# A change to a kernel

A Trainium2 kernel in raw Bass. Each change is traced through the code before it is run; then its result is given, and at the end why.

## The inputs

From the reference program:

~~~python
D_MODEL = 1024
BATCH = 1
SEQ = 256
DEPTH = 2
CHUNK = 64
N_A = DEPTH // 2
N_B = DEPTH - N_A
HGRN_EXPAND = 128
HGRN_HEADS = D_MODEL // 128
HGRN_FDIM = HGRN_HEADS * HGRN_EXPAND
HGRN_VDIM = D_MODEL // HGRN_HEADS
DIFF_HEADS = D_MODEL // 128
DIFF_HEAD_DIM = D_MODEL // DIFF_HEADS // 2
Q_BLOCK = 128
REL_BUCKETS = 32
REL_MAX_DIST = 128
D_FF = 4 * D_MODEL
EPS = 1e-6
NEG_INF = -1e30
DEPTH_2 = 1
PLE_DIM = 256
MIX_WIDTH = D_MODEL
ATTN_WIDTH = MIX_WIDTH // 2
CONV_WIDTH = MIX_WIDTH - ATTN_WIDTH
V_DIM = 64
NOPE_DIM = 64
ROPE_DIM = 32
N_ATTN_HEADS = ATTN_WIDTH // V_DIM
Q_RANK = D_MODEL // 4
KV_RANK = D_MODEL // 4
N_CONV_GROUPS = 8
CONV_K = 3
IN_COLS = Q_RANK + KV_RANK + ROPE_DIM + 3 * CONV_WIDTH
D_FF_2 = ((8 * D_MODEL // 3 + 255) // 256) * 256
ROPE_THETA = 10000.0
_drawn_inputs = setup_inputs
def setup_inputs(seed=0):
    out = dict(first_inputs(seed))
    for name, value in second_inputs(seed + 1).items():
        if name != "x":
            out[name + "_2"] = value
    return out
def setup_inputs(seed=0):
    import zlib
    import numpy as np
    out = dict(_drawn_inputs(seed))
    spreads = {}
    factors = {'b_norm_pre': 3.206,
     'q_norm_2': 8.0,
     'kv_norm_2': 3.491,
     'attn_group_norm_2': 3.529,
     'conv_group_norm_2': 3.605,
     'ffn_post_norm_2': 3.006,
     'ple_norm_2': 4.9}
    for name, (base, spread) in spreads.items():
        noise = np.random.default_rng([zlib.crc32(name.encode()), seed]).standard_normal(out[name].shape)
        drawn = base * np.exp(spread * noise) if base else spread * noise
        out[name] = __import__('jax').numpy.asarray(drawn.astype(out[name].dtype))
    for name, factor in factors.items():
        out[name] = (out[name] * factor).astype(out[name].dtype)
    return out
~~~

## The kernel

This version passes the check below. Parts that the changes do not touch are left out, as marked.

~~~python
import math
from contextlib import ExitStack
import numpy as np
import concourse.bass as bass
from concourse import mybir
F32 = mybir.dt.float32
F32R = mybir.dt.float32r
I32 = mybir.dt.int32
U32 = mybir.dt.uint32
ALU = mybir.AluOpType
ACT = mybir.ActivationFunctionType
AX = mybir.AxisListType
P = 128
D = 1024
S = 256
KT = D // P
FF = 4 * D
FF2 = 2816
HEADS = 8
CHUNK = 64
AH = 8
NOPE, ROPE, VD = 64, 32, 64
# ... lines 23 to 25 left out
EPS = 1e-6
# ... lines 27 to 33 left out
T_PICK = T_CAUSAL + P
T_LEVEL = T_PICK + 2 * P
# ... lines 36 to 40 left out
TABLE_COLS = T_BUCKET + REL
# ... lines 42 to 57 left out
    half = ROPE // 2
# ... lines 59 to 76 left out
V_ATT, V_CNV, V_Q, V_KV2, V_GATE, V_SUBLN = 104, 108, 112, 114, 116, 117
N_VEC = 118
# ... lines 79 to 81 left out
V_A_PRE = N_VEC + N_VEC2
# ... lines 83 to 91 left out
DIRECT_LAST = {"a_out": "a_post", "down0": "m0_post", "b_out": "b_post", "down1": "m1_post", "out2": "mix_post",
               "down2": "f_post", "pg": None}
UNIT0, PAIR0, COPY0 = {}, {}, {}
_u = _p = _c = 0
for _name, _per, _pairs in STREAM:
    UNIT0[_name], PAIR0[_name], COPY0[_name] = _u, _p, _c
# ... lines 98 to 100 left out
N_UNITS = _u
# ... lines 102 to 109 left out
POSTS = [x for x in DIRECT_LAST.values() if x is not None]
# ... lines 111 to 125 left out
XS_LIST = [("x", 4), ("hgrn", 4), ("m0", 8), ("kv", 8), ("b", 4), ("attn", 4), ("m1", 8), ("mix", 8),
           ("cq", 1), ("ckv", 1), ("p", 1), ("conv", 2), ("att", 2), ("f", 8), ("last", 8)]
XS0, XN0 = {}, {}
_s = _n = 0
for _name, _pairs in XS_LIST:
    XS0[_name], XN0[_name] = _s, _n
# ... lines 132 to 137 stand in the diff
OH_BANK = ((2, 3), (2, 7))
def unit_bank_of(n):
# ... lines 140 to 142 left out
MIX_UNITS = ["c0", "x0", "b0", "c1", "x1", "b1"]
MIX_BANK = {"cq": 2, "ckv": 3, "kr": 7, "c0": 0, "x0": 2, "b0": 2, "c1": 0, "x1": 2, "b1": 0}
UQ_BANK = (1, 5, 6, 3)
# ... lines 146 to 152 stand in the diff
GROUP_COL = [0, 4, 6, 8, 12, 14]
SCORE_BANK, TURN_BANK, VALUE_BANK = (5, 6), 7, (1, 3)
def layered_kernel(nc, a, out):
    ctx = ExitStack()
    with ctx:
# ... lines 158 to 170 left out
        xs = sb("xs", [P, KT, 2 * S], F32R)
        mo = sb("mo", [P, KT, S])
        sq = sb("sq", [P, KT, S])
        tmp = sb("tmp", [P, 2, 2, S])
        ms = sb("ms", [P, S])
# ... lines 176 to 182 left out
        table = sb("table", [P, TABLE_COLS])
        vec = sb("vec", [P, N_VEC + N_VEC2 + KT])
        vrow_pre = sb("vrow_pre", [KT, P])
# ... lines 186 to 247 left out
        epsmix = over("epsmix", [P, S], F32, 8 * K8 + 7168)
# ... lines 249 to 252 left out
        ple = over("ple", [P, KT, S], F32, 10 * K8)
        rowbuf = over("rowbuf", [P, 2, D], F32, 0)
        ps = ctx.enter_context(nc.psum_tensor("ps", [P, 8, 512], F32))
        NS, B5, B6, B7 = 4, 5, 6, 7
        rel_dram = nc.dram_tensor("rel_rows", [16, REL], F32, kind="Internal").ap()
        def sem(name):
            return ctx.enter_context(nc.semaphore(name))
# ... lines 260 to 262 left out
        w_used = sem("w_used")
        small_ready = sem("small_ready")
        pair_copied = sem("pair_copied")
        pair_summed = sem("pair_summed")
        sq_ready = sem("sq_ready")
        sq_used = sem("sq_used")
        eps_ready = sem("eps_ready")
        sq_added = sem("sq_added")
        ms_ready = sem("ms_ready")
# ... lines 272 to 274 left out
        h_first = sem("h_first")
        xn_ready = sem("xn_ready")
        xs_hi = sem("xs_hi")
# ... lines 278 to 285 stand in the diff
        spread = sem("spread")
# ... lines 287 to 290 left out
        x_turned = sem("x_turned")
# ... lines 292 to 307 left out
        fold_ready, tail_done = sem("fold_ready"), sem("tail_done")
# ... lines 309 to 315 left out
        z_act, z_dve = sem("z_act"), sem("z_dve")
# ... lines 317 to 323 left out
        diag_ready, att_turned = sem("diag_ready"), sem("att_turned")
# ... lines 325 to 331 stand in the diff
        ones = table[:, T_ONES:T_ONES + P]
        def wait_tile(e, r, t):
            e.wait_ge(h_tile, KT * r + (t + 1 if t < 4 else (t // 2 + 1) * 2))
# ... lines 335 to 348 left out
        def _(sp):
            xrow = mo[:, :, :].rearrange("p a b -> p (a b)").rearrange("p (m n) -> p m n", m=2)
# ... lines 351 to 357 stand in the diff
                g0 = 2 * (u0 + j) + part
                s = g0 % SLOTS
                turn = g0 // SLOTS + reg * (stepu // 2)
                wait(sp, lo_ready, SLOTS * turn - SLOTS + s + 1)
# ... lines 362 to 364 left out
                sp.dma_start(dst, src).then_inc(raw_in[s], 16)
# ... lines 366 to 429 left out
            def down2(i):
                for half in range(2):
                    for j in range(3):
                        for part in range(2):
                            nk = min(4, FF2 // P - 8 * j - 4 * part)
                            load("down2", (6, i), 3 * half + j, part,
                                 rows(a["w_down_2"][0], (8 * j + 4 * part) * P, nk, 256 * (2 * i + half), 256),
# ... lines 437 to 448 stand in the diff
            def quantum(s, kt0, nk, last_kt, x, kind, pset, kk0=0, tiles=(0, 1)):
                hi, lo = w_hi[:, s, :].rearrange("p (k n) -> p k n", k=4), w_lo[:, s, :].rearrange("p (k n) -> p k n", k=4)
                for kk in range(kk0, kk0 + nk):
                    kt = kt0 + kk
                    first, last = kt == 0, kt == last_kt
                    for n in tiles:
                        bank = 2 * pset + n
# ... lines 456 to 505 left out
            def first_two_by_tile(name, x, waits, after):
                u, p = UNIT0[name], PAIR0[name]
                pe.wait_ge(pair_summed, p)
                for k in range(KT):
                    for b in range(2):
                        if k % 4 == 0:
                            pe.wait_ge(lo_ready, 2 * (u + b) + k // 4 + 1)
                        if b == 0:
                            waits(k, 1)
                        o = quantum((2 * (u + b) + k // 4) % SLOTS, 4 * (k // 4), 1, KT - 1, x, "feat", (p + b) % 2, kk0=k % 4)
                        if b == 0 and k in (3, 7):
                            o.then_inc(w_used, 1)
                        elif (b, k) == (1, 7):
# ... lines 519 to 526 stand in the diff
                        if n == 1:
                            o.then_inc(w_used, 1)
# ... lines 529 to 535 stand in the diff
                    peel = pairs // body_pairs
                u0, p0 = UNIT0[name], PAIR0[name]
                def body(i):
                    if two and isinstance(i, int) and i == 0:
                        if name in BY_TILE_FIRST:
                            first_two_by_tile(name, x, waits, after)
                        else:
                            first_two(name, x, waits, after)
                        return
                    for b in range(body_pairs):
                        pr = i * body_pairs + b + p0
                        pset = (p0 + b) % 2
                        wait(pe, pair_summed, pr - 1)
# ... lines 549 to 561 stand in the diff
                                s = slot_of(u0, du, part)
                                wait(pe, lo_ready, 2 * u + part + 1)
                                kt0 = 8 * j + 4 * part
                                nk = min(4, last_kt + 1 - kt0)
                                if waits is not None:
                                    waits(kt0, nk)
                                quantum(s, kt0, nk, last_kt, x, kind, pset).then_inc(w_used, 1)
# ... lines 569 to 571 left out
            def xs_wait(name):
                def w(kt0, nk):
                    pe.wait_ge(xs_ready, XS0[name] + (kt0 + nk if name in BY_TILE else (kt0 + nk) // 2))
                return w
# ... lines 576 to 584 left out
            def sums(name):
                wait(pe, ms_ready, MEAN[name])
                k = (SQ0[name] + 3) % 4
                if name in POSTS:
# ... lines 589 to 591 left out
                    mm(ps[:, NS, 0:S], ones, sq[:, 2 * k + 1, :], start=False, stop=True).then_inc(sq_used, 1)
                elif name in PRE_ADDED:
                    pe.wait_ge(sq_added, ADD0[name] + 3)
                    mm(ps[:, NS, 0:S], ones, sq[:, 2 * k, :], start=True, stop=False)
                    mm(ps[:, NS, 0:S], ones, sq[:, 2 * k + 1, :], start=False, stop=True).then_inc(sq_used, 4)
                else:
                    for j in range(SQ_PAIRS[name]):
                        sum_pair(name, j)
# ... lines 600 to 606 stand in the diff
                    pe.wait_ge(x_in[g // 2], 16)
                for t in range(2):
                    for m in range(2):
# ... lines 610 to 620 stand in the diff
                nc.tensor.transpose(ps[:, B5, N_VEC:N_VEC + N_VEC2], vrow2[:, :], ident[0:N_VEC2, 0:N_VEC2])\
                    .then_inc(vec_turned, 1)
                pe.wait_ge(small_in, 32)
                pe.wait_ge(tab2_in, 16)
                mm(ps[0:16, B6, :], relb[:, :], table[0:32, T_BUCKET:T_BUCKET + REL], start=True, stop=True)\
                    .then_inc(rel_mul, 1)
            pe.wait_ge(pre_ready, 1)
            x_wait = xs_wait("x")
# ... lines 629 to 645 left out
            def step(n):
                quad, k = n // QUAD_STEPS, n % QUAD_STEPS
                bank = NS + n % 3
# ... lines 649 to 676 left out
            def head_outputs(quad):
# ... lines 678 to 680 left out
                for tile in range(2):
                    bank = OH_BANK[quad][tile]
# ... lines 683 to 809 left out
            def narrow(name, part, nk=4, kk0=0):
                u = UNIT0[name]
                pe.wait_ge(lo_ready, 2 * u + part + 1)
                return quantum((2 * u + part) % SLOTS, 4 * part, nk, KT - 1, xs, "one_bank", MIX_BANK[name], kk0)
# ... lines 814 to 825 left out
            for part in range(2):
# ... lines 827 to 829 left out
                for kk in range(4):
                    kt = 4 * part + kk
                    o_ap = ps[:, MIX_BANK["kr"], 0:S]
                    mm(o_ap, khi[:, kk, 0:P], xs[:, kt, 0:S], start=(kt == 0), stop=False)
                    mm(o_ap, khi[:, kk, 0:P], xs[:, kt, S:2 * S], start=False, stop=False)
                    o = mm(o_ap, klo[:, kk, 0:P], xs[:, kt, 0:S], start=False, stop=(kt == KT - 1))
# ... lines 836 to 843 stand in the diff
                mm(o_ap, w_hi[:, s, cols], xk[:, 0:S], start=first, stop=False)
                mm(o_ap, w_hi[:, s, cols], xk[:, S:2 * S], start=False, stop=False)
                return mm(o_ap, w_lo[:, s, cols], xk[:, 0:S], start=False, stop=last)
            pe.wait_ge(xs_ready, XS0["cq"] + 1)
            pe.wait_ge(lo_ready, 2 * UNIT0["uq"] + 2)
            for j in range(4):
                if j == 3:
                    pe.wait_ge(xs_ready, XS0["ckv"] + 1)
                    pe.wait_ge(sq_ready, READY0["ckv"] + 1)
                for n in range(2):
                    for kt in range(2):
                        o = short_tile("uq", kt, slice((2 * j + n) * P, (2 * j + n + 1) * P), UQ_BANK[j], n, 0,
                                       kt == 0, kt == 1)
# ... lines 857 to 891 left out
            def scores2(g):
                qt, heads = GROUPS[g]
                keys, bank = (S if qt else P), SCORE_BANK[g % 2]
# ... lines 895 to 959 left out
                        o = short_tile("ple", kt, slice((2 * j + n) * P, (2 * j + n + 1) * P), PLE_BANK[j], n, 4,
                                       kt == 0 and n == 0, kt == 1 and n == 1)
# ... lines 962 to 1006 left out
            for part in range(2):
                pe.wait_ge(lo_ready, 2 * (u + 2) + part + 1)
                quantum((2 * (u + 2) + part) % SLOTS, 4 * part, 4, KT - 1, xs_m, "feat", p % 2).then_inc(w_used, 1)
            pe.wait_ge(pair_summed, p + 2)
            pe.wait_ge(lo_ready, 2 * (u + 3) + 2)
            split_unit(u + 3, 0, KT - 1, xs_m, "direct", (p + 1) % 2)
            sums("mix_post")
            keep_streaming(9)
            stream("gu", xs, pairs=22, waits=xs_wait("f"), after=lambda: sums("f_pre"), two=True)
# ... lines 1016 to 1029 stand in the diff
            chain = [0]
            def link(ins):
# ... lines 1032 to 1038 stand in the diff
                if unit >= N_UNITS:
                    return
                g0 = 2 * unit + part
                s = g0 % SLOTS
                act.wait_ge(raw_in[s], 16 * (g0 // SLOTS + 1) + reg * (8 * stepu))
                wait(act, w_used, g0 + 1 - SLOTS + reg * (2 * stepu))
                raw, dst = w_raw[:, s, :], w_hi[:, s, :]
                if unit == UNIT0["kr"] and stepu == 0:
                    r = raw[:, 0:4 * ROPE].rearrange("p (k c n) -> p k c n", k=4, c=1)
                    d = dst.rearrange("p (k c n) -> p k c n", k=4, c=8)
                    fn(d[:, :, 0:3, :], r.broadcast_to([P, 4, 3, ROPE]), ACT.Copy)
                    fn(d[:, :, 3, 0:16], r[:, :, 0, 16:32], ACT.Copy)
                    o = fn(d[:, :, 3, 16:32], r[:, :, 0, 0:16], ACT.Copy)
                elif unit == UNIT0["uq"] and stepu == 0:
                    r = raw[:, 0:AH * QD].rearrange("p (h n) -> p h n", h=AH)
                    d = dst.rearrange("p (h n) -> p h n", h=AH)
                    fn(d[:, :, 0:QD], r, ACT.Copy)
                    fn(d[:, :, QD:QD + 16], r[:, :, NOPE + 16:QD], ACT.Copy)
                    o = fn(d[:, :, QD + 16:P], r[:, :, NOPE:NOPE + 16], ACT.Copy)
                elif unit == UNIT0["ukv"] and stepu == 0:
                    r = raw.rearrange("p (h n) -> p h n", h=AH)
                    fn(dst[:, 0:AH * NOPE].rearrange("p (h n) -> p h n", h=AH), r[:, :, 0:NOPE], ACT.Copy)
                    o = fn(dst[:, AH * NOPE:].rearrange("p (h n) -> p h n", h=AH), r[:, :, NOPE:], ACT.Copy)
                else:
                    o = fn(dst, raw, ACT.Copy)
                o.then_inc(hi_ready, 1)
# ... lines 1065 to 1095 left out
            def tail(name, unit, pair):
# ... lines 1097 to 1106 left out
            def root(name):
                wait(act, rstd_ready, ROOT[name])
                act.wait_ge(sq_used, SQ0[name] + SQ_PAIRS[name])
                fn(guess[:, :], ps[:, NS, 0:S], ACT.Ln, scale=1.0 / NORM_WIDTH.get(name, D),
                   bias=0.0 if name in GUARDED else eps_col).then_inc(ln_ready, 1)
                act.wait_ge(ln_ready, ROOT[name] + 1)
                fn(guess[:, :], guess[:, :], ACT.Exp, scale=-0.5).then_inc(guess_ready, 1)
            def high_w(dst, wcol, r, pairs=range(4)):
                for j in pairs:
                    if r is None:
                        act.wait_ge(h_first, j + 1)
                    else:
                        wait_tile(act, r, 2 * j + 1)
                    for t in (2 * j, 2 * j + 1):
                        o = fn(dst[:, t, 0:S], h[:, t, :], ACT.Copy, scale=vec[:, wcol + t:wcol + t + 1])
                    o.then_inc(xs_hi, 1)
            def take_heads(j):
                src = ps[:, B7, :].rearrange("p (a b) -> p a b", a=2)
# ... lines 1125 to 1134 left out
            def residual(name_post, name_pre, r, wcol):
                root(name_post)
                hi(NEXT_UNIT[name_post] + 1, part=1)
                for t in range(KT):
                    wait_tile(act, r, t)
                    fn(xs[:, t, 0:S], h[:, t, :], ACT.Copy,
                       scale=1.0 if wcol is None else vec[:, wcol + t:wcol + t + 1]).then_inc(xs_hi, 1)
                    if t % 2 and name_pre is not None:
                        square(name_pre, t // 2, h[:, t - 1:t + 1, :], None, 0)
            def root_tables():
# ... lines 1145 to 1153 stand in the diff
                u, p = UNIT0[name] + j, PAIR0[name] + j
                hi(u + 2, part=0)
                if copies:
                    copy_second(w_used, 2 * (u + 1), p % 2, p - 1, scale)
# ... lines 1158 to 1164 stand in the diff
            root("x")
            act.wait_ge(lb_sub, 1)
# ... lines 1167 to 1309 left out
            def root_eps(name):
# ... lines 1311 to 1314 left out
                fn(guess[:, :], guess[:, :], ACT.Exp, scale=-0.5).then_inc(guess_ready, 1)
            def narrow_high(name, wcol, t0):
                bank = MIX_BANK[name]
                act.wait_ge(w_used, 2 * (UNIT0[name] + 1))
                for t in range(2):
                    o = fn(xs_s[:, t0 + t, 0:S], ps[:, bank, t * S:(t + 1) * S], ACT.Copy,
                           scale=vec[:, wcol + t:wcol + t + 1])
                o.then_inc(xs_hi, 1)
# ... lines 1323 to 1335 stand in the diff
            fn(cc[:, 0:2, :], ps[:, MIX_BANK["c0"], :].rearrange("p (a t) -> p a t", a=2), ACT.Copy).then_inc(z_act, 1)
            root_eps("ckv")
# ... lines 1338 to 1366 left out
            def square_tok(qt):
                act.wait_ge(o2_ready, 4 + 2 * qt)
                fn(spare[:, :], o_tok[:, qt, :], ACT.Square, accum_out=stat_t[:, 0, qt:qt + 1]).then_inc(o2_squared, 1)
# ... lines 1370 to 1391 left out
            hi(UNIT0["out2"], part=0)
            square_tok(0)
            copy_turned2(5)
# ... lines 1395 to 1413 stand in the diff
                    o = fn(xs_m[:, 4 + 2 * j + t, 0:S], ps[:, B5 + j, t * S:(t + 1) * S], ACT.Copy,
                           scale=vec[:, V_ATT + 2 * j + t:V_ATT + 2 * j + t + 1])
                o.then_inc(xs_hi, 1)
            act.wait_ge(z_act, BY_ACT["ple3"])
# ... lines 1418 to 1426 left out
            def gu_body(i):
                first = isinstance(i, int) and i == 0
                for b in range(2):
# ... lines 1430 to 1438 left out
                    if b == 1:
                        act.wait_ge(u_ready, i + 33)
                        fn(us[:, bass.ds(2 * i, 2), 0:S], mo[:, 4:6, :], ACT.Copy).then_inc(u_hi, 1)
            times(act, 11, gu_body, 1)
            root_tables()
# ... lines 1444 to 1462 stand in the diff
            chain = [0]
            def link(ins):
                chain[0] += 1
                ins.then_inc(dve_chain, 1)
                dve.wait_ge(dve_chain, chain[0])
            def lo(unit, reg=0, stepu=0, part=0):
                if isinstance(reg, int):
                    unit, reg, stepu = unit + reg * stepu, 0, 0
                if unit >= N_UNITS:
                    return
                g0 = 2 * unit + part
                s = g0 % SLOTS
                dve.wait_ge(hi_ready, g0 + 1 + reg * (2 * stepu))
                raw, hi, dst = w_raw[:, s, :], w_hi[:, s, :].bitcast(F32), w_lo[:, s, :]
                def sub(d, x, y):
                    return v.tensor_tensor(d, x, y, ALU.subtract)
                if unit == UNIT0["kr"] and stepu == 0:
                    r = raw[:, 0:4 * ROPE].rearrange("p (k c n) -> p k c n", k=4, c=1)
                    d = dst.rearrange("p (k c n) -> p k c n", k=4, c=8)
                    g = hi.rearrange("p (k c n) -> p k c n", k=4, c=8)
                    sub(d[:, :, 0:3, :], r.broadcast_to([P, 4, 3, ROPE]), g[:, :, 0:3, :])
                    sub(d[:, :, 3, 0:16], r[:, :, 0, 16:32], g[:, :, 3, 0:16])
                    o = sub(d[:, :, 3, 16:32], r[:, :, 0, 0:16], g[:, :, 3, 16:32])
                elif unit == UNIT0["uq"] and stepu == 0:
                    r = raw[:, 0:AH * QD].rearrange("p (h n) -> p h n", h=AH)
                    d = dst.rearrange("p (h n) -> p h n", h=AH)
                    g = hi.rearrange("p (h n) -> p h n", h=AH)
                    sub(d[:, :, 0:QD], r, g[:, :, 0:QD])
                    sub(d[:, :, QD:QD + 16], r[:, :, NOPE + 16:QD], g[:, :, QD:QD + 16])
                    o = sub(d[:, :, QD + 16:P], r[:, :, NOPE:NOPE + 16], g[:, :, QD + 16:P])
                elif unit == UNIT0["ukv"] and stepu == 0:
                    r = raw.rearrange("p (h n) -> p h n", h=AH)
                    n0 = AH * NOPE
                    sub(dst[:, 0:n0].rearrange("p (h n) -> p h n", h=AH), r[:, :, 0:NOPE],
                        hi[:, 0:n0].rearrange("p (h n) -> p h n", h=AH))
                    o = sub(dst[:, n0:].rearrange("p (h n) -> p h n", h=AH), r[:, :, NOPE:],
                            hi[:, n0:].rearrange("p (h n) -> p h n", h=AH))
                else:
                    o = sub(dst, raw, hi)
                o.then_inc(lo_ready, 1)
            def total(pset, dst, rows_=P):
                return v.tensor_tensor(dst, ps[0:rows_, 2 * pset:2 * pset + 2, 0:S], tmp[0:rows_, pset, :, :], ALU.add)
            def one(name, j, dst, take=None):
                u, p = UNIT0[name] + j, PAIR0[name] + j
                lo(u + 2, part=0)
                dve.wait_ge(pair_copied, COPY0[name] + j + 1)
                if take is None:
                    total(p % 2, dst).then_inc(pair_summed, 1)
                else:
                    take(p % 2)
                lo(u + 2, part=1)
# ... lines 1514 to 1572 left out
            def low_w(xname, wcol, dst, j):
                dve.wait_ge(xs_hi, XS0[xname] + j + 1)
                for t in (2 * j, 2 * j + 1):
                    o = v.scalar_tensor_tensor(dst[:, t, S:2 * S], h[:, t, :], vec[:, wcol + t:wcol + t + 1],
                                               dst[:, t, 0:S].bitcast(F32), ALU.mult, ALU.subtract)
                o.then_inc(xs_ready, 1)
            def post(name, wcol, r, xname, wnext=None):
# ... lines 1580 to 1591 left out
                for t in range(4):
                    link(weigh(mo, mo, wcol, t))
                    v.tensor_tensor(h[:, t, :], h[:, t, :], mo[:, t, :], ALU.add).then_inc(h_tile, 1)
                    if t:
                        low_tile(t - 1)
                for t in (4, 6):
                    weigh(mo, mo, wcol, t)
                    link(weigh(mo, mo, wcol, t + 1))
                    v.tensor_tensor(h[:, t:t + 2, :], h[:, t:t + 2, :], mo[:, t:t + 2, :], ALU.add).then_inc(h_tile, 2)
                    if t == 4:
                        low_tile(3)
# ... lines 1603 to 1620 stand in the diff
                dve.wait_ge(vec_turned, 1)
                v.tensor_copy(vec[:, 0:V_A_PRE], ps[:, B5, 0:V_A_PRE]).then_inc(vec_ready, 1)
                dve.wait_ge(vec_ready, 1)
                lbv = vec[:, V_LB:V_LB + 8]
                v.tensor_tensor(small[:, 0:8], lbv, lbv, ALU.subtract).then_inc(lb_sub, 1)
                dve.wait_ge(rel_mul, 1)
                v.tensor_copy(relv[:, :], ps[0:16, B6, :]).then_inc(rel_copied, 1)
                dve.wait_ge(small_in, 32)
# ... lines 1629 to 1645 left out
            def angles():
# ... lines 1647 to 1652 left out
                c1 = 6.28125
# ... lines 1654 to 1664 left out
            def unit_bank(n):
                bank = unit_bank_of(n)
# ... lines 1667 to 1894 left out
            def row_max(c):
# ... lines 1896 to 1898 left out
                src = ps[:, c % 4, :].rearrange("p (m t) -> p m t", m=2)
# ... lines 1900 to 1926 left out
            def ms_eps(name):
                dve.wait_ge(sq_used, SQ0[name] + SQ_PAIRS[name])
                v.scalar_tensor_tensor(ms[:, :], ps[:, NS, 0:S], 1.0 / NORM_WIDTH[name], epsmix[:, :], ALU.mult, ALU.add)\
                    .then_inc(ms_ready, 1)
# ... lines 1931 to 1936 left out
            def narrow_low(name, wcol, t0):
                dve.wait_ge(xs_hi, XS0[name] + 1)
                dve.wait_ge(sq_ready, READY0[name] + 1)
                for t in range(2):
                    o = v.scalar_tensor_tensor(xs_s[:, t0 + t, S:2 * S], ps[:, MIX_BANK[name], t * S:(t + 1) * S],
                                               vec[:, wcol + t:wcol + t + 1], xs_s[:, t0 + t, 0:S].bitcast(F32),
                                               ALU.mult, ALU.subtract)
                o.then_inc(xs_ready, 1)
            def two(t):
# ... lines 1946 to 1948 left out
            hr, sr = slice(NOPE, QD), slice(QD, P)
            lo(UNIT0["kr"], part=0)
# ... lines 1951 to 1961 stand in the diff
            v.tensor_tensor(zr[hr, :], ps[sr, kb, 0:S], sin[sr, :], ALU.mult).then_inc(z_dve, 1)
            dve.wait_ge(z_dve, BY_DVE["kr"])
# ... lines 1964 to 1972 stand in the diff
            lo(UNIT0["x0"], part=0)
            def uq_pair(j):
                if j < 3:
                    dve.wait_ge(small_ready, SHORT[f"uq{j}"])
                else:
                    dve.wait_ge(w_used, 2 * (UNIT0["uq"] + 1))
                v.tensor_tensor(lq[:, 2 * j:2 * j + 2, :], bank2(UQ_BANK[j]), two(qtab), ALU.mult).then_inc(z_dve, 1)
# ... lines 1980 to 1986 left out
            ms_eps("ckv")
# ... lines 1988 to 2009 left out
            def max2(g):
# ... lines 2011 to 2013 left out
                src = ps[:, SCORE_BANK[g % 2], :].rearrange("p (h t) -> p h t", h=n)
# ... lines 2015 to 2017 left out
            def take2(g):
                qt, heads = GROUPS[g]
                n, n0 = len(heads), GROUP_COL[g]
                dve.wait_ge(prob2_ready, g + 1)
                link(v.reciprocal(stat2[:, 3, n0:n0 + n], stat2[:, 2, n0:n0 + n]))
                dve.wait_ge(values2_done, g + 1)
                c = slice(heads[0] * VD, (heads[-1] + 1) * VD)
                v.tensor_tensor(o_tok[:, qt, c].rearrange("p (h d) -> p h d", h=n),
                                ps[:, VALUE_BANK[qt], c].rearrange("p (h d) -> p h d", h=n),
                                stat2[:, 3, n0:n0 + n].rearrange("p (h d) -> p h d", d=1).broadcast_to([P, n, VD]),
                                ALU.mult).then_inc(o2_ready, 1)
# ... lines 2029 to 2066 left out
            lo(UNIT0["ple"], part=1)
            take2(3)
            gate_y(1, "b1")
# ... lines 2070 to 2076 stand in the diff
                for t in (2 * j, 2 * j + 1):
# ... lines 2078 to 2083 stand in the diff
            dve.wait_ge(att_ms, 1)
            lo(UNIT0["out2"], part=1)
            lo(UNIT0["out2"] + 1, part=0)
# ... lines 2087 to 2090 left out
            for qt in range(2):
                v.tensor_scalar(diag[:, qt, :], ident, stat_t[:, 4, qt:qt + 1], None, ALU.mult).then_inc(diag_ready, 1)
# ... lines 2093 to 2115 left out
            u0, p0, c0 = UNIT0["gu"], PAIR0["gu"], COPY0["gu"]
            def gu_body(i):
                first = isinstance(i, int) and i == 0
                for b in range(2):
                    pset = (p0 + b) % 2
# ... lines 2121 to 2137 left out
                    if b == 1:
# ... lines 2139 to 2143 left out
                        v.tensor_tensor(t[:, :, S:2 * S], mo[:, 4:6, :], t[:, :, 0:S].bitcast(F32), ALU.subtract)\
                            .then_inc(us_ready, 1)
# ... lines 2146 to 2163 stand in the diff
            g.memset(eps_col, EPS).then_inc(eps_ready, 1)
            row = 0
            for name, which, n in VEC_ROWS:
                src = a[name] if which is None else a[name][which]
                pool.dma_start(vrow[row:row + n, :], src.rearrange("(a b) -> a b", b=P)).then_inc(vec_in, 16)
                row += n
            pool.dma_start(vrow2[0:12, :], a["conv_w_2"][0].rearrange("k (a b) -> (k a) b", b=P)).then_inc(vec_in, 16)
            pool.dma_start(vrow2[12:20, :], a["a_lb"][0].rearrange("(a b) -> a b", b=P)).then_inc(vec_in, 16)
            pool.dma_start(table[:, T_LEVEL:], a["tables"][:, T_LEVEL:]).then_inc(tab2_in, 16)
# ... lines 2173 to 2269 left out
def kernel(**inputs):
# ... lines 2271 to 2274 left out
    for name in _INS:
        x = np.ascontiguousarray(inputs[name])
        arrays[f"in_{name}"] = x
        aps[name] = nc.dram_tensor(f"in_{name}", x.shape, mybir.dt.from_np(x.dtype), kind="ExternalInput").ap()
    arrays["in_tables"] = shape_tables()
    aps["tables"] = nc.dram_tensor("in_tables", (P, TABLE_COLS), F32, kind="ExternalInput").ap()
# ... lines 2281 to 2284 left out
~~~

## The check

Each version is built for the chip and then run in the instruction-level simulator with its race detector on. The run must end, and the outputs must be finite and agree with the reference within bounds. A version can fail by a data race, a semaphore race, a deadlock, NaN or inf, wrong values, a read of memory that it has not written, or a refusal by the build. The simulator fills memory that was never written with NaN and refuses most reads of bytes that still belong to an earlier tile.

## Change 1, to the kernel above

~~~diff
--- before.py
+++ after.py
@@ -132,6 +132,7 @@
     _s += _pairs
     if _name in ("hgrn", "attn", "p", "conv"):
         _n += _pairs
+LAST_BANK = 2 * ((PAIR0["pg"] + 3) % 2)
 HGRN_QUANTA = 32
 FIRST_STEP, QUAD_STEPS = 9, 9
 F_AT = {b: HEADS * (S - 2 * S // b) for b in (2, 4, 8, 16, 32, 64)}
@@ -146,7 +147,7 @@
 UK_BANK = (0, 1)
 UV_BANK = (7, 3)
 PLE_BANK = (5, 6, 2, 7)
-BY_ACT = {name: n + 1 for n, name in enumerate(["c0", "v0", "v1", "c1", "ple0", "ple1", "ple2", "ple3"])}
+BY_ACT = {name: n + 1 for n, name in enumerate(["c0", "v0", "v1", "c1", "ple2", "ple0", "ple1", "ple3"])}
 BY_DVE = {name: n + 1 for n, name in enumerate(["kr", "uq0", "uq1", "uq2", "uq3", "x0", "uk0", "uk1", "b0", "x1", "b1"])}
 SHORT = {name: n + 1 for n, name in enumerate(["uq0", "uq1", "uq2", "uk0", "uk1", "v0"])}
 GROUPS = [(0, (0, 1, 2, 3)), (1, (0, 1)), (1, (2, 3)), (0, (4, 5, 6, 7)), (1, (4, 5)), (1, (6, 7))]
@@ -278,8 +279,8 @@
         xs_ready = sem("xs_ready")
         act_chain = sem("act_chain")
         dve_chain = sem("dve_chain")
-        tab_in, tab2_in, pre_in, vec_in, small_in, p_in = (
-            sem(n) for n in ("tab_in", "tab2_in", "pre_in", "vec_in", "small_in", "p_in"))
+        ident_in, tab_in, tab2_in, pre_in, vec_in, small_in, p_in = (
+            sem(n) for n in ("ident_in", "tab_in", "tab2_in", "pre_in", "vec_in", "small_in", "p_in"))
         x_in = [sem(f"x_in{i}") for i in range(2)]
         pre_turned, pre_ready = sem("pre_turned"), sem("pre_ready")
         rstd_ready = sem("rstd_ready")
@@ -325,7 +326,8 @@
         p_turned = sem("p_turned")
         pg_sum, pg_sig, pg_mul = sem("pg_sum"), sem("pg_sig"), sem("pg_mul")
         row_turned, out_done = sem("row_turned"), sem("out_done")
-        row_copied = [sem(f"row_copied{m}") for m in range(2)]
+        last_turned, last_taken = sem("last_turned"), sem("last_taken")
+        row_copied = [sem(f"row_copied{m}") for m in range(3)]
         block = ctx.enter_context(nc.Block())
         ident = table[:, T_IDENT:T_IDENT + P]
         eps_col = small[:, 40:41]
@@ -351,7 +353,6 @@
             for i in range(2):
                 c = slice(i * D // 2, (i + 1) * D // 2)
                 sp.dma_start(xrow[:, :, c], a["x"][0].rearrange("(m p) n -> p m n", p=P)[:, :, c]).then_inc(x_in[i], 16)
-            sp.dma_start(vrow_pre[:, :], a["a_norm_pre"][0].rearrange("(a b) -> a b", b=P)).then_inc(pre_in, 16)
             def load(name, i, j, part, src, cols=QCOLS):
                 stepu, reg = i
                 u0 = UNIT0[name]
@@ -437,12 +438,16 @@
                                  nk * 256)
             times(sp, 2, down2)
             square("pg", a["w_ple_gate_2"][0], 4)
-            for half in range(2):
-                c = slice(half * D // 2, (half + 1) * D // 2)
-                for m in range(2):
-                    sp.wait_ge(row_copied[half], m + 1)
-                    sp.dma_start(out[0, m * P:(m + 1) * P, c], rowbuf[:, m, c]).then_inc(out_done, 16)
-            sp.wait_ge(out_done, 64)
+            for m in range(2):
+                sp.wait_ge(row_copied[0], m + 1)
+                sp.dma_start(out[0, m * P:(m + 1) * P, 0:512], rowbuf[:, m, 0:512]).then_inc(out_done, 16)
+            sp.wait_ge(row_copied[2], 1)
+            sp.dma_start(out[0, 0:P, 768:D], rowbuf[:, 0, 768:D]).then_inc(out_done, 16)
+            sp.wait_ge(row_copied[1], 1)
+            sp.dma_start(out[0].rearrange("(m p) n -> p m n", p=P)[:, :, 512:768], rowbuf[:, :, 512:768]).then_inc(out_done, 16)
+            sp.wait_ge(row_copied[2], 2)
+            sp.dma_start(out[0, P:S, 768:D], rowbuf[:, 1, 768:D]).then_inc(out_done, 16)
+            sp.wait_ge(out_done, 80)
         @block.tensor
         def _(pe):
             mm = nc.tensor.matmul
@@ -519,8 +524,10 @@
                             o.then_inc(w_used, 2)
                 if after is not None:
                     after()
-            def split_unit(u, kt0, last_kt, x, kind, pset):
+            def split_unit(u, kt0, last_kt, x, kind, pset, between_tiles=None):
                 for n in range(2):
+                    if n == 1 and between_tiles is not None:
+                        between_tiles()
                     for part in range(2):
                         nk = min(4, last_kt + 1 - kt0 - 4 * part)
                         o = quantum((2 * u + part) % SLOTS, kt0 + 4 * part, nk, last_kt, x, kind, pset, tiles=(n,))
@@ -529,7 +536,7 @@
                         elif part == 1:
                             o.then_inc(tail_done, 1)
             def stream(name, x, kinds=("feat",), per=1, pairs=4, body_pairs=2, peel=0, last_kt=KT - 1, waits=None,
-                       after=None, two=False, first_pair=None):
+                       after=None, two=False, first_pair=None, between_tiles=None):
                 peel = max(peel, int(two))
                 direct = name in DIRECT_LAST
                 if direct:
@@ -549,13 +556,13 @@
                         for j in range(per):
                             du = b * per + j
                             tail = direct and i * body_pairs + b == pairs - 1
-                            kind = "direct" if tail else kinds[b % len(kinds)]
-                            if tail and j == per - 1 and DIRECT_LAST[name] is not None:
+                            kind = ("tok" if name == "pg" else "direct") if tail else kinds[b % len(kinds)]
+                            if tail and j == per - 1:
                                 u = u0 + du + i * (body_pairs * per)
                                 pe.wait_ge(lo_ready, 2 * u + 2)
                                 if waits is not None:
                                     waits(8 * j, last_kt + 1 - 8 * j)
-                                split_unit(u, 8 * j, last_kt, x, kind, pset)
+                                split_unit(u, 8 * j, last_kt, x, kind, pset, between_tiles)
                                 continue
                             for part in range(2):
                                 u = u0 + du + i * (body_pairs * per)
@@ -600,7 +607,9 @@
             def keep_streaming(n):
                 for _ in range(n):
                     mm(ps[:, B6, 0:S], ident, table[:, T_IDENT:T_IDENT + S], start=True, stop=True)
-            pe.wait_ge(tab_in, 16)
+            pe.wait_ge(ident_in, 16)
+            pe.wait_ge(pre_in, 16)
+            nc.tensor.transpose(ps[:, 3, 0:KT], vrow_pre[:, :], ident[0:KT, 0:KT]).then_inc(pre_turned, 1)
             xrow = mo[:, :, :].rearrange("p a b -> p (a b)").rearrange("p (m n) -> p m n", m=2)
             for g in range(4):
                 if g % 2 == 0:
@@ -610,11 +619,9 @@
                         o = nc.tensor.transpose(ps[:, 4 + g, t * S + m * P:t * S + (m + 1) * P],
                                                 xrow[:, m, (2 * g + t) * P:(2 * g + t + 1) * P], ident)
                 o.then_inc(x_turned, 1)
-                if g == 1:
-                    pe.wait_ge(pre_in, 16)
-                    nc.tensor.transpose(ps[:, 3, 0:KT], vrow_pre[:, :], ident[0:KT, 0:KT]).then_inc(pre_turned, 1)
             def setup_rest():
                 pe.wait_ge(h_first, 4)
+                pe.wait_ge(tab_in, 16)
                 sums("x")
                 pe.wait_ge(vec_in, 16 * N_DMA_VEC)
                 nc.tensor.transpose(ps[:, B5, 0:N_VEC], vrow[:, :], ident[0:N_VEC, 0:N_VEC])
@@ -836,8 +843,8 @@
                 o.then_inc(w_used, 1)
             sums("mix_pre")
             narrow("c0", 0).then_inc(w_used, 1)
+            narrow("c0", 1).then_inc(w_used, 1)
             sums("cq")
-            narrow("c0", 1).then_inc(w_used, 1)
             def short_tile(name, kt, cols, bank, n, xi, first, last):
                 s = (2 * UNIT0[name] + kt) % SLOTS
                 o_ap, xk = ps[:, bank, n * S:(n + 1) * S], xs_s[:, xi + kt, :]
@@ -1016,14 +1023,27 @@
             stream("down2", us, per=3, waits=us_wait(32), last_kt=FF2 // P - 1)
             sums("f_post")
             keep_streaming(9)
-            stream("pg", xs, waits=xs_wait("last"), two=True)
-            for half in range(2):
-                pe.wait_ge(pg_mul, 2 * half + 2)
+            def turn_last():
+                pe.wait_ge(xs_ready, XS0["last"] + KT)
+                for n, (src, bank) in enumerate(((h, B5), (ple, B7))):
+                    for m in range(2):
+                        for t in range(2):
+                            o = nc.tensor.transpose(ps[:, bank, m * S + t * P:m * S + (t + 1) * P],
+                                                    src[:, 6 + t, m * P:(m + 1) * P], ident)
+                    o.then_inc(last_turned, 1)
+            def turn_rows():
+                pe.wait_ge(pg_mul, 2)
                 for m in range(2):
                     for t in range(4):
-                        o = nc.tensor.transpose(ps[:, 4 + 2 * m + half, t * P:(t + 1) * P],
-                                                h[:, 4 * half + t, m * P:(m + 1) * P], ident)
+                        o = nc.tensor.transpose(ps[:, 4 + 2 * m, t * P:(t + 1) * P], h[:, t, m * P:(m + 1) * P], ident)
                     o.then_inc(row_turned, 1)
+            stream("pg", xs, waits=xs_wait("last"), two=True, after=turn_last, between_tiles=turn_rows)
+            pe.wait_ge(pg_mul, 3)
+            pe.wait_ge(last_taken, 1)
+            for m in range(2):
+                for t in range(2):
+                    o = nc.tensor.transpose(ps[:, B5, m * S + t * P:m * S + (t + 1) * P], h[:, 4 + t, m * P:(m + 1) * P], ident)
+            o.then_inc(row_turned, 1)
         @block.scalar
         def _(act):
             fn = nc.scalar.activation
@@ -1032,7 +1052,9 @@
                 chain[0] += 1
                 ins.then_inc(act_chain, 1)
                 act.wait_ge(act_chain, chain[0])
-            act.dma_start(table[:, 0:T_LEVEL], a["tables"][:, 0:T_LEVEL]).then_inc(tab_in, 16)
+            act.dma_start(table[:, 0:P], a["tables"][:, 0:P]).then_inc(ident_in, 16)
+            act.dma_start(vrow_pre[:, :], a["a_norm_pre"][0].rearrange("(a b) -> a b", b=P)).then_inc(pre_in, 16)
+            act.dma_start(table[:, P:T_LEVEL], a["tables"][:, P:T_LEVEL]).then_inc(tab_in, 16)
             def hi(unit, reg=0, stepu=0, part=0):
                 if isinstance(reg, int):
                     unit, reg, stepu = unit + reg * stepu, 0, 0
@@ -1145,9 +1167,14 @@
                 nc.scalar.preload_act_table_set("natural_log_exp_and_others")
             def silu_tables():
                 nc.scalar.preload_act_table_set("silu_and_others")
+            root_tables()
             act.wait_ge(pre_ready, 1)
             for j in range(4):
-                high_w(xs, V_A_PRE, None, [j])
+                act.wait_ge(x_turned, j + 1)
+                for t in range(2):
+                    o = fn(xs[:, 2 * j + t, 0:S], ps[:, 4 + j, t * S:(t + 1) * S], ACT.Copy,
+                           scale=vec[:, V_A_PRE + 2 * j + t:V_A_PRE + 2 * j + t + 1])
+                o.then_inc(xs_hi, 1)
                 hi(j // 2, part=j % 2)
             squares("x", h, h_first, 0)
             def one(name, j, copies=True, scale=1.0):
@@ -1158,7 +1185,6 @@
                 hi(u + 2, part=1)
             def hi_q(q):
                 hi(q // 2, part=q % 2)
-            root_tables()
             hi_q(4)
             act.wait_ge(eps_ready, 1)
             hi_q(5)
@@ -1323,13 +1349,13 @@
                 square(name, 0, ps[:, bank, :].rearrange("p (a t) -> p a t", a=2), None, 0)
             hi(UNIT0["kr"], part=0)
             hi(UNIT0["kr"], part=1)
+            narrow_high("cq", V_Q, 0)
             hi(UNIT0["c0"], part=0)
-            narrow_high("cq", V_Q, 0)
-            root("mix_pre")
             hi(UNIT0["c0"], part=1)
-            narrow_high("ckv", V_KV2, 2)
             for part in range(2):
                 hi(UNIT0["uq"], part=part)
+            root("mix_pre")
+            narrow_high("ckv", V_KV2, 2)
             root_eps("cq")
             hi(UNIT0["x0"], part=0)
             act.wait_ge(w_used, 2 * (UNIT0["c0"] + 1))
@@ -1395,19 +1421,22 @@
             square("conv", 1, cy[:, 2:4, :], y_ready, 2)
             hi(UNIT0["out2"], part=1)
             root_eps("conv")
-            square_tok(1)
             high("conv", 0, cy, xs_m)
             high("conv", 1, cy, xs_m)
+            square_tok(1)
+            def take_ple(j):
+                fn(ple[:, 2 * j:2 * j + 2, :], ps[:, PLE_BANK[j], :].rearrange("p (a t) -> p a t", a=2), ACT.Copy)\
+                    .then_inc(z_act, 1)
+            act.wait_ge(w_used, 2 * (UNIT0["ple"] + 1))
+            take_ple(2)
+            hi(UNIT0["out2"] + 1, part=0)
             act.wait_ge(att_ms, 1)
             link(fn(stat_t[:, 2, :], stat_t[:, 1, :], ACT.Ln))
             fn(stat_t[:, 2, :], stat_t[:, 2, :], ACT.Exp, scale=-0.5).then_inc(att_guess, 1)
-            hi(UNIT0["out2"] + 1, part=0)
-            act.wait_ge(w_used, 2 * (UNIT0["ple"] + 1))
-            for j in range(4):
-                fn(ple[:, 2 * j:2 * j + 2, :], ps[:, PLE_BANK[j], :].rearrange("p (a t) -> p a t", a=2), ACT.Copy)\
-                    .then_inc(z_act, 1)
-                if j == 1:
-                    hi(UNIT0["out2"] + 1, part=1)
+            take_ple(0)
+            take_ple(1)
+            hi(UNIT0["out2"] + 1, part=1)
+            take_ple(3)
             for j in range(2):
                 act.wait_ge(att_turned, j + 1)
                 for t in range(2):
@@ -1444,19 +1473,22 @@
             deep_to_mo("down2", 3, "f_post")
             residual("f_post", None, 5, None)
             silu_tables()
-            for j in range(4):
-                if j < 3:
-                    one("pg", j)
-                    act.wait_ge(pg_sum, j + 1)
-                    src = mo[:, 2 * j:2 * j + 2, :]
-                else:
-                    p = PAIR0["pg"] + 3
-                    act.wait_ge(w_used, 2 * N_UNITS)
-                    src = ps[:, 2 * (p % 2):2 * (p % 2) + 2, 0:S]
-                fn(mo[:, 2 * j:2 * j + 2, :], src, ACT.Sigmoid).then_inc(pg_sig, 1)
+            for j in range(3):
+                one("pg", j)
+                act.wait_ge(pg_sum, j + 1)
+                fn(mo[:, 2 * j:2 * j + 2, :], mo[:, 2 * j:2 * j + 2, :], ACT.Sigmoid).then_inc(pg_sig, 1)
+                if j == 0:
+                    act.wait_ge(last_turned, 1)
+                    fn(rowbuf[:, :, 768:D], ps[:, B5, :].rearrange("p (m c) -> p m c", m=2), ACT.Copy).then_inc(last_taken, 1)
+            act.wait_ge(tail_done, len(POSTS) + 1)
+            fn(mo[:, 6, :], ps[:, LAST_BANK, 0:S], ACT.Sigmoid).then_inc(pg_sig, 1)
             for m in range(2):
                 act.wait_ge(row_turned, m + 1)
                 fn(rowbuf[:, m, 0:512], ps[:, 4 + 2 * m, :], ACT.Copy).then_inc(row_copied[0], 1)
+            act.wait_ge(w_used, 2 * N_UNITS)
+            fn(mo[:, 7, :], ps[:, LAST_BANK + 1, 0:S], ACT.Sigmoid).then_inc(pg_sig, 1)
+            act.wait_ge(row_turned, 3)
+            fn(rowbuf[:, :, 512:768], ps[:, B5, :].rearrange("p (m c) -> p m c", m=2), ACT.Copy).then_inc(row_copied[1], 1)
         @block.vector
         def _(dve):
             v = nc.vector
@@ -1603,18 +1635,20 @@
                         lo(following + 1, part=1)
                     low_tile(t)
                     low_tile(t + 1)
+            dve.wait_ge(pre_turned, 1)
+            v.tensor_copy(vec[:, V_A_PRE:V_A_PRE + KT], ps[:, 3, 0:KT]).then_inc(pre_ready, 1)
+            dve.wait_ge(pre_ready, 1)
+            for j in range(4):
+                dve.wait_ge(xs_hi, XS0["x"] + j + 1)
+                for t in range(2):
+                    wcol = V_A_PRE + 2 * j + t
+                    o = v.scalar_tensor_tensor(xs[:, 2 * j + t, S:2 * S], ps[:, 4 + j, t * S:(t + 1) * S], vec[:, wcol:wcol + 1],
+                                               xs[:, 2 * j + t, 0:S].bitcast(F32), ALU.mult, ALU.subtract)
+                o.then_inc(xs_ready, 1)
+                lo(j // 2, part=j % 2)
             for g in range(4):
-                dve.wait_ge(x_turned, g + 1)
                 v.tensor_copy(h[:, 2 * g:2 * g + 2, :], ps[:, 4 + g, :].rearrange("p (a b) -> p a b", a=2))\
                     .then_inc(h_first, 1)
-                if g == 1:
-                    dve.wait_ge(pre_turned, 1)
-                    v.tensor_copy(vec[:, V_A_PRE:V_A_PRE + KT], ps[:, 3, 0:KT]).then_inc(pre_ready, 1)
-            dve.wait_ge(pre_ready, 1)
-            dve.wait_ge(h_first, 4)
-            for j in range(4):
-                low_w("x", V_A_PRE, xs, j)
-                lo(j // 2, part=j % 2)
             def first_norm():
                 norm("x")
             def small_work():
@@ -1951,11 +1985,14 @@
             lo(UNIT0["kr"], part=1)
             lo(UNIT0["c0"], part=0)
             narrow_low("cq", V_Q, 0)
+            lo(UNIT0["c0"], part=1)
+            for part in range(2):
+                lo(UNIT0["uq"], part=part)
             norm("mix_pre")
-            v.tensor_scalar(epsmix[:, :], ms[:, :], EPS, None, ALU.mult)
+            link(v.tensor_scalar(epsmix[:, :], ms[:, :], EPS, None, ALU.mult))
+            narrow_low("ckv", V_KV2, 2)
+            ms_eps("cq")
             v.tensor_tensor(fold[:, :], rstd[:, :], rstd[:, :], ALU.mult)
-            lo(UNIT0["c0"], part=1)
-            narrow_low("ckv", V_KV2, 2)
             dve.wait_ge(w_used, 2 * (UNIT0["kr"] + 1))
             kb = MIX_BANK["kr"]
             v.tensor_tensor(rot[hr, :], ps[hr, kb, 0:S], sin[hr, :], ALU.mult)
@@ -1964,9 +2001,6 @@
             link(v.tensor_tensor(rot[hr, :], rot[hr, :], zr[hr, :], ALU.add))
             link(v.tensor_tensor(rot[hr, :], rot[hr, :], rstd[hr, :], ALU.mult))
             v.tensor_copy(rot[sr, :], rot[hr, :]).then_inc(rot_ready, 1)
-            for part in range(2):
-                lo(UNIT0["uq"], part=part)
-            ms_eps("cq")
             dve.wait_ge(ms_ready, MEAN["cq"] + 1)
             newton("cq", rstd2)
             link(v.tensor_tensor(qtab[:, :], sin[:, :], rstd2[:, :], ALU.mult))
@@ -2070,7 +2104,6 @@
             lo(UNIT0["out2"], part=0)
             take2(4)
             ms_eps("conv")
-            take2(5)
             dve.wait_ge(ms_ready, MEAN["conv"] + 1)
             newton("conv", rstd2)
             for j in range(2):
@@ -2078,6 +2111,7 @@
                     o = weigh(cy, cy, V_CNV, t, rstd2)
                 o.then_inc(xn_ready, 1)
             low("conv", 0, cy, xs_m)
+            take2(5)
             low("conv", 1, cy, xs_m)
             dve.wait_ge(o2_squared, 2)
             v.tensor_scalar(stat_t[:, 1, :], stat_t[:, 0, :], 1.0 / CONV, EPS, ALU.mult, ALU.add).then_inc(att_ms, 1)
@@ -2146,18 +2180,22 @@
             times(dve, 11, gu_body, 1)
             product_to_mo("down2", per=3)
             post("f_post", V_F_POST, 5, "last")
-            for j in range(4):
-                if j < 3:
-                    one("pg", j, mo[:, 2 * j:2 * j + 2, :])
-                    dve.wait_ge(pair_summed, PAIR0["pg"] + j + 1)
-                    dve.sem_inc(pg_sum, 1)
+            for j in range(3):
+                one("pg", j, mo[:, 2 * j:2 * j + 2, :])
+                dve.wait_ge(pair_summed, PAIR0["pg"] + j + 1)
+                dve.sem_inc(pg_sum, 1)
                 dve.wait_ge(pg_sig, j + 1)
                 pr = slice(2 * j, 2 * j + 2)
                 link(v.tensor_tensor(mo[:, pr, :], mo[:, pr, :], ple[:, pr, :], ALU.mult))
                 v.tensor_tensor(h[:, pr, :], h[:, pr, :], mo[:, pr, :], ALU.add).then_inc(pg_mul, 1)
+                if j == 0:
+                    dve.wait_ge(last_turned, 2)
+                    v.tensor_copy(sq[:, 0:2, :], ps[:, B7, :].rearrange("p (m c) -> p m c", m=2))
+            dve.wait_ge(last_taken, 1)
             for m in range(2):
-                dve.wait_ge(row_turned, m + 3)
-                v.tensor_copy(rowbuf[:, m, 512:1024], ps[:, 5 + 2 * m, :]).then_inc(row_copied[1], 1)
+                dve.wait_ge(pg_sig, 4 + m)
+                link(v.tensor_tensor(mo[:, 6 + m, :], mo[:, 6 + m, :], sq[:, m, :], ALU.mult))
+                v.tensor_tensor(rowbuf[:, m, 768:D], rowbuf[:, m, 768:D], mo[:, 6 + m, :], ALU.add).then_inc(row_copied[2], 1)
         @block.gpsimd
         def _(pool):
             g = nc.gpsimd
~~~

### Trace

1. Hunks in order.
 - `LAST_BANK = 2 * ((PAIR0["pg"] + 3) % 2)`; `BY_ACT` order becomes ple2, ple0, ple1, ple3.
 - New semaphores `ident_in`, `last_turned`, `last_taken`, a third `row_copied`.
 - SP: the `vrow_pre` load moves to ACT; output becomes five DMAs, final wait 80.
 - PE: `split_unit` and `stream` gain `between_tiles`; pg's tail becomes "tok"; the opening waits `ident_in`; `tab_in` moves to `setup_rest`; `narrow("c0", 1)` precedes `sums("cq")`; `turn_last`, `turn_rows` and a last transpose group are added on banks 4, 5, 6, 7.
 - ACT: three table/vector loads; `root_tables` earlier; xs high parts taken from PSUM; cq/ckv, conv/ple and pg-tail reorders.
 - DVE: matching reorders; `sq[:, 0:2, :]` and `rowbuf` 768:D take new uses.

2. Opening, PE. `ident_in` covers table columns 0:P. Is `ident` there? The constant `T_IDENT` is left out; the split at P fits an identity in the first columns. `ones` is first needed by `sums("x")`, and `pe.wait_ge(tab_in, 16)` now precedes it. The later `vec_turned`, `rel_mul` and sums therefore still carry `tab_in` to other engines. Whether a left-out reader relied on `x_turned` for it cannot be seen.

3. Opening, banks. PE writes bank 3 (vector) and then 4..7. DVE copies bank 3 after `pre_turned`, and ACT waits `pre_ready` before scaling with `vec`. For j=0 ACT waits `x_turned` 1 and reads bank 4; DVE waits `xs_hi` 1 before reading bank 4. For j=3 the bank is 7 with `xs_hi` 4. So ACT and DVE never hold one bank together, and PE's transposes are writing only later banks. The `h` copies follow the j=3 wait, so no ACT read is open. Could PE overwrite banks 4 and 5 first? `setup_rest` waits `h_first` 4. ACT's `squares("x", h, h_first, 0)` follows and is fed by those copies. The value is the same: high = round(x·w), low = x·w − high.

4. Opening, progress. ACT j needs `x_turned` and weights only; DVE j needs `xs_hi` j+1 and `hi_ready`. The four `hi` quanta are issued by ACT in the order in which DVE does `lo`. No cycle.

5. cq/ckv region. ACT is now kr, kr, cq high, c0 0, c0 1, uq 0, uq 1, `root("mix_pre")`, ckv high. DVE is kr, c0 0, cq low, c0 1, uq 0, uq 1, `norm("mix_pre")`, epsmix, ckv low, `ms_eps("cq")`. Does a wait close on itself? PE gets through kr, `sums("mix_pre")` and c0 with no need of the root, so `w_used` climbs for the uq slots. `sums("cq")` waits `ms_ready`, which the norm supplies after uq's lo. uq's matmuls come later. `xs_ready` still counts cq before ckv.

6. Same region, buffers. `ms_eps("cq")` overwrites `ms`, and epsmix reads it first; the new `link` completes epsmix before `ms_eps` reads it. `fold` reads `rstd`, not `ms`, so moving it is harmless; links follow before later reads. Bank NS: `sums("cq")` is held by the `ms_ready` wait; the lines in which the norm orders ACT's Ln read are left out, but that relation to `ms_ready` is not altered.

7. conv/ple. `take_ple` runs 2, 0, 1, 3, so `z_act` reaches 5 for ple2, 6, 7, and 8 for ple3, exactly the new `BY_ACT`. ACT now waits for ple's `w_used` before producing `att_guess`. A cycle would need PE's ple matmuls to follow the diagonal transposes; the PE order there is partly left out, and the ple lines print ahead of the out2 units. `square_tok(1)` waits `o2_ready` 6, fed by `take2(5)`, which follows `low("conv", 0)`, itself needing only the first conv high that ACT does earlier. It closes. `lo(out2 + 1, part=0)` comes after `att_ms` on DVE, and its hi is now before ACT's `att_ms` wait.

8. pg tail, counts. Each `split_unit` gives one `tail_done`: n=0, part 1. With six names in `POSTS`, pg's is the seventh, and ACT waits `len(POSTS) + 1` = 7. With n=1 both parts increment `w_used`, so it still ends at `2 * N_UNITS`. `pg_sig` is 3 after the loop, then 4 and 5; DVE waits 4 and 5. Output: two DMAs from `row_copied[0]`, one each after `[2]`=1, `[1]`=1 and `[2]`=2, making 5·16 = 80.

9. pg tail, layout. The pset is (p0+1)%2, equal to `LAST_BANK / 2`. "tok" puts token tile n in bank 2·pset+n with 256 features, if it writes 0:S complete as the token units elsewhere suggest; the quantum body is left out. `turn_last` places h tiles 6, 7 as tokens in B5 and ple's in B7, at m·S + t·P, so `rowbuf[:, m, 768:D]`, `sq[:, m, :]` and `mo[:, 6 + m, :]` agree as [128, 256]. These tiles of h are no longer multiplied feature-wise, and `pg_mul` only reaches 3.

10. pg tail, progress. DVE at j=0 waits `last_turned` 2, ACT waits 1. PE gives both in `after`, once the first two pairs are done, without needing anything past `xs_ready`; hi and lo of the third unit were issued in `one("pg", 0)` before those waits. Pair 3 needs lo of the fourth unit from j=1, then its tile 0, then `turn_rows` waits `pg_mul` 2, also from j=1. ACT waits `tail_done` only after j=2, whose pair precedes the tail. After `turn_rows` PE does tile 1, then waits `pg_mul` 3 and `last_taken` 1, both met earlier on their engines. No cycle.

11. pg tail, hazards. B5 is rewritten by PE after `last_taken`. Banks 4 and 6 are free of the f_post reads through the post chain. ACT reads `LAST_BANK` while PE fills `LAST_BANK + 1`: different banks, which the Trainium skill's PSUM page says is safe. Is `sq` still being read by PE? `sums("f_post")` finished before the norm that led to `xs_ready`. Is the overlaid `rowbuf` still a live operand? ACT's write waits `last_turned`, issued by PE behind down2; the skill's TensorE page states that matmuls complete in program order, so down2's operand reads are over.

12. DVE's `sq` copy has no increment, and the m loop reads it; the links at j=1 and j=2 wait on later DVE instructions in the strict FIFO. Its product is linked before the add, and `last_taken` orders ACT's rowbuf write before the in-place add. New operands stay within VectorE, ScalarE and fp32 transpose rules; none gives VectorE two PSUM inputs.

13. No printed line yields a fault. The riskiest new access is the early write of `rowbuf` over the shared region, closed by `last_turned` behind down2. The left-out "tok" body and PE order near ple leave some doubt. The forecast is a pass.

Verdict before the run: it passes the check (chance of passing: 82 in 100).

### Result

The version passed the check. It also gave the right result on a Trainium2 chip.

## Why change 1 passed

A near version failed with a data race:

~~~text
RaceCondition: Single-core race (core 0)
READ(epsmix_123) without proper synchronization with prior op WRITE(epsmix_123) which is DVE instruction #735, but this READ is only synchronized with DVE instructions through #734.
Prior Instruction I-9427 : DVE TensorScalarPtr wait:S[rstd_ready]>=8 out=[dt.float32@epsmix_123_set:[[256, 128], [1, 256]]] in=[dt.float32@ms_57_set:[[256, 128], [1, 256]], 0.000001] op0=AluOpType.mult reverse0=False op1=AluOpType.bypass reverse1=False apply_transpose=False is_tensor_scalar_addr=False is_scalar_tensor_tensor=False is_tensor_tensor_scan=False negate_second_output=False 
[cut]
~~~

From that version to this one:

~~~diff
--- before.py
+++ after.py
@@ -1990,5 +1990,5 @@
                 lo(UNIT0["uq"], part=part)
             norm("mix_pre")
-            v.tensor_scalar(epsmix[:, :], ms[:, :], EPS, None, ALU.mult)
+            link(v.tensor_scalar(epsmix[:, :], ms[:, :], EPS, None, ALU.mult))
             narrow_low("ckv", V_KV2, 2)
             ms_eps("cq")
~~~

The easiest break is the move of `ms_eps("cq")`. It reads `epsmix[:, :]` as a tensor input on VectorE, and the same engine writes `epsmix` shortly before.

In the earlier kernel several waits on DVE's own semaphores stood between the two, among them the `link(...)` calls on `rot` and `dve.wait_ge(z_dve, BY_DVE["kr"])`. Waiting on a later DVE instruction covered the `epsmix` write, because the queue is in order.

The change lifts `ms_eps("cq")` above those waits. Only `narrow_low("ckv", V_KV2, 2)` is left between, and its printed waits are on `xs_hi` and `sq_ready`, not on DVE's completion. `link(v.tensor_scalar(epsmix...` supplies the order: it increments `dve_chain` and waits for it.

The near version lacked only that `link`. Its message names the write, I-9427, DVE instruction #735, and says that the read is synchronized only through #734. The printed part cuts off the reader; `ms_eps("cq")` is the likely one.

The rule is the skill's VectorE page: the DRAIN does not make a same-engine read-after-write safe, and a semaphore does. That page also measured one intervening DVE op as enough, and `narrow_low` puts two there, so a wrong result from the near version on a chip is unclear, and no chip run of it is shown.

The trace in hindsight. The forecast was right. Step 6 decided it: "the new `link` completes epsmix before `ms_eps` reads it" is the one line that separates this version from the near one. It did not say which waits protected the pair earlier. 

Steps 2, 5, 6, 7, 9 and 11 rest partly on left-out lines: the place of `T_IDENT`, the `MEAN` values, the norm's order, part of PE's order, the "tok" body and the overlay. The passing run settles these doubts for the simulator, and the right result on the chip for that run.

To carry over. When a VectorE read is moved nearer to a VectorE write of the same buffer, list the waits on that engine's own completion that stood between them. If none remains, look for a new one between the write and the read.
